# A change to a kernel

A Trainium2 kernel in Tile. Each change is traced through the code before it is run; then its result is given, and at the end why.

## The inputs

From the reference program:

~~~python
D_MODEL = 1024
BATCH = 1
SEQ = 512
DEPTH = 1
FOX_HEADS = 8
FOX_HEAD_DIM = 64
FOX_WIDTH = FOX_HEADS * FOX_HEAD_DIM
DIFF_HEADS = 4
DIFF_QK_DIM = 64
DIFF_V_DIM = 2 * DIFF_QK_DIM
DIFF_WIDTH = DIFF_HEADS * DIFF_V_DIM
BRANCH_WIDTH = 512
N_BRANCHES = 2
BLOCK_Q = 128
ROPE_THETA = 10000.0
NORM_EPS = 1e-6
SUBLN_EPS = 1e-5
SPLIT_SIZES = [
    FOX_WIDTH,
    FOX_WIDTH,
    FOX_WIDTH,
    FOX_HEADS,
    FOX_WIDTH,
    DIFF_HEADS * 2 * DIFF_QK_DIM,
    DIFF_HEADS * 2 * DIFF_QK_DIM,
    DIFF_WIDTH,
    DIFF_WIDTH,
    N_BRANCHES * D_MODEL,
]
N_IN = sum(SPLIT_SIZES)
SPLIT_POINTS = [int(v) for v in np.cumsum(SPLIT_SIZES)[:-1]]
MEM_LEN = 256
A_HEADS = 8
A_HEAD_DIM = 64
A_WIDTH = A_HEADS * A_HEAD_DIM
MOBA_BLOCK = 256
MOBA_TOPK = 3
Q_BLOCK = 128
G_HEADS = 4
G_WIDTH = D_MODEL - A_WIDTH
G_HEAD_V = G_WIDTH // G_HEADS
G_KEY_WIDTH = G_WIDTH // 2
G_HEAD_K = G_KEY_WIDTH // G_HEADS
G_GATE_RANK = 16
G_GATE_NORM = 16.0
G_CHUNK = 64
X_HEADS = 4
def setup_inputs(seed=0):
    out = dict(first_inputs(seed))
    for name, value in second_inputs(seed + 1).items():
        if name != "x":
            out[name + "_2"] = value
    return out
def setup_inputs(seed=0):
    import zlib
    import numpy as np
    out = dict(_drawn_inputs(seed))
    spreads = {}
    factors = {'b_gate_2': 3.925,
     'g_norm_2': 4.151,
     'norm_xattn_2': 8.0,
     'norm_mem_2': 8.0,
     'norm_mlp_2': 6.568}
    for name, (base, spread) in spreads.items():
        noise = np.random.default_rng([zlib.crc32(name.encode()), seed]).standard_normal(out[name].shape)
        drawn = base * np.exp(spread * noise) if base else spread * noise
        out[name] = __import__('jax').numpy.asarray(drawn.astype(out[name].dtype))
    for name, factor in factors.items():
        out[name] = (out[name] * factor).astype(out[name].dtype)
    return out
~~~

## The kernel

This version passes the check below. Parts that the changes do not touch are left out, as marked.

~~~python
import math
from bisect import bisect_right
from contextlib import ExitStack
import numpy as np
import concourse.bass as bass
import concourse.tile as tile
from concourse import mybir
from concourse._compat import with_exitstack
from concourse.masks import make_identity
F32 = mybir.dt.float32
F32R = mybir.dt.float32r
U8 = mybir.dt.uint8
# ... lines 13 to 17 left out
P = 128
T = 512
D = 1024
NT = T // P
BIG = 1e30
HUGE = 3e38
LEVELS = (64, 32, 16, 8, 4, 2, 1)
NWIN = 640
IDLE, LOG, DEPS, WR, STALL = [], [], {}, {}, []
class Event:
    def __init__(self):
        self.at = None
class Pool:
    def __init__(self, pe, pool, bufs):
        self.pe, self.pool, self.bufs, self.rings = pe, pool, bufs, {}
    def __enter__(self):
        self.tiles = self.pool.__enter__()
# ... lines 35 to 39 left out
    def tile(self, shape, dtype, **args):
        z = self.tiles.tile(shape, dtype, **args)
        self.pe.place(z, self.rings.setdefault(args.get("tag", args["name"]), []), args.get("bufs", self.bufs))
        return z
class Weave:
# ... lines 45 to 53 left out
        return Pool(self, self.tc.tile_pool(**args), args["bufs"])
    def place(self, tile, ring, bufs):
        self.catch_up()
        ring.append(ring[-bufs] if len(ring) >= bufs else np.full((2, 4, max(4096, math.prod(tile.shape[1:]))), self.floor))
        self.cells[tile.name] = ring[-1]
        self.fresh[tile.name] = (self.turns.setdefault(id(ring), [0.0]))
    def _cell(self, ap):
# ... lines 61 to 64 left out
        row = ap.ap[0][0] or math.prod(t.shape[1:])
        p0, off = divmod(ap.offset, math.prod(t.shape[1:]))
        q0, q1 = p0 // 32, (p0 + ap.ap[0][1] + 31) // 32
        c = c[:, q0:q1, off:]
        return np.lib.stride_tricks.as_strided(
            c, (2, q1 - q0, *[n for _, n in ap.ap[1:]]), (*c.strides[:2], *[8 * s for s, _ in ap.ap[1:]]))
# ... lines 71 to 92 left out
    def _trace(self, i):
# ... lines 94 to 106 left out
        turns = [self.fresh.pop(a.tensor.name) for a in outs if a.tensor.name in self.fresh]
# ... lines 108 to 144 left out
    def settle(self):
        self.catch_up()
        for z in self.order.values():
            z.sort(key=lambda x: x[:2])
            for (_, _, a), (_, _, b) in zip(z, z[1:]):
# ... lines 150 to 156 left out
    def until(self, *aps):
        self.catch_up()
        return max(0.0, max(self._cell(a)[0].max() for a in aps) + self.IN["PE"] - self.now)
    def free(self, bank):
        return self._cell(bank).max() + self.IN["PE"] if bank is not None else 0.0
    def _chain(self, cost, o, *ins):
        self.catch_up()
        i = self.nc.cur_bb.bb.instructions[-1]
        if self.last is not None:
# ... lines 166 to 179 left out
    def mm(self, o, lhsT, rhs, start, stop):
        self.nc.tensor.matmul(o, lhsT, rhs, start=start, stop=stop)
        n, m = o.free_size(), o.partition_size()
        if rhs.dtype == F32R:
            cost = max(n / 2.4, 53.0)
        else:
            cost = 4 * max(n / 2.4, 27.0)
        self._chain(cost, o, lhsT, rhs)
    def mm3(self, o, lh, ll, rh, rl, start, stop):
        self.mm(o, lh, rh, start, False)
        self.mm(o, lh, rl, False, False)
        self.mm(o, ll, rh, False, stop)
# ... lines 192 to 197 left out
    def run(self):
        while self.streams:
            soonest = None
            for item in list(self.streams):
                gen, at, ev = item
                if ev is not None:
                    if ev.at is None:
                        continue
                    at = ev.at
                if at <= self.now:
# ... lines 208 to 213 left out
                soonest = at if soonest is None else min(soonest, at)
            else:
                assert soonest is not None, "streams wait for each other"
# ... lines 217 to 220 left out
def two_block_kernel(ctx: ExitStack, tc: tile.TileContext, a: dict, out: bass.AP):
# ... lines 222 to 229 left out
    wts = ctx.enter_context(pe.pool(name="wts", bufs=4))
# ... lines 231 to 235 left out
    def bank():
        pe.catch_up()
        i = min((z for z in range(8) if z not in taken.values()), key=lambda z: (pe.free(banks[z]), given[z]))
        z = psum.tile([P, 512], F32, tag=f"b{i}", name=f"b{i}")
        taken[z.name], given[i], banks[i] = i, max(given) + 1, z[:, :]
        return z
    def room(n=1):
        pe.catch_up()
        return max(0.0, sorted(pe.free(banks[z]) for z in range(8) if z not in taken.values())[n - 1] - pe.now)
    def put(z):
        taken.pop(z.name)
# ... lines 247 to 253 left out
    def ev(name):
        return events.setdefault(name, Event())
    def done(name):
        ev(name).at = pe.now + pe.after()
    def split(h, l, src, scale=None):
        hf = h.bitcast(F32)
        if scale is None:
            nc.scalar.copy(h, src)
            nc.vector.tensor_tensor(l, src, hf, op=ALU.subtract)
        else:
            nc.scalar.activation(h, src, AF.Copy, scale=scale)
            nc.vector.scalar_tensor_tensor(l, src, scale, hf, op0=ALU.mult, op1=ALU.subtract)
    def pair(pool, shape, tag, bufs=1):
        h = pool.tile(shape, F32R, tag=tag + "_h", name=tag + "_h", bufs=bufs)
        l = pool.tile(shape, F32R, tag=tag + "_l", name=tag + "_l", bufs=bufs)
# ... lines 269 to 275 left out
    def fetch(pool, src, bufs):
        c = src.shape[1]
        raw = pool.tile([P, src.shape[0] // P * c], F32, tag="raw", name="raw", bufs=bufs)
        nc.sync.dma_start(raw.rearrange("p (k c) -> p k c", c=c), src.rearrange("(k p) c -> p k c", p=P))
        return raw
    def load_w(src):
        k, c = src.shape[0] // P, src.shape[1]
        raw = early.pop(0) if early else fetch(wts, src, 2)
        wh = wts.tile([P, k * c], F32R, tag="wh", name="wh")
        wl = wts.tile([P, k * c], F32R, tag="wl", name="wl")
        split(wh, wl, raw)
        loaded.append(tuple(z.rearrange("p (k c) -> p k c", c=c) for z in (wh, wl)))
    def ahead(n):
        while len(loaded) < n and queue:
            load_w(queue.pop(0))
    def next_w(extra=AHEAD):
        ahead(1 + extra)
        return loaded.pop(0)
    class ProjT:
        def __init__(self, srcT, src, evac, need=(), name=None, n=T):
            self.srcT, self.evac, self.need, self.name, self.n = srcT, evac, need, name, n
            self.kts = src.shape[0] // P
            cw = 1024 // self.kts
            self.blocks = [src[:, c:c + cw] for c in range(0, src.shape[1], cw)]
            self.cw = cw
            queue.extend(self.blocks)
        def part(self, acc, w, c, lo, hi):
            (xh, xl), (wh, wl) = self.srcT, w
            yield pe.until(wh, wl)
# ... lines 305 to 308 left out
        def run(self):
            for e in self.need:
                yield ev(e)
            m = 0
            for _ in self.blocks:
                w = next_w()
                for j in range(self.cw // P):
                    yield room()
                    acc = bank()
                    yield from self.part(acc, w, slice(j * P, j * P + P), 0, self.n)
                    self.evac(m, acc[:, :self.n])
                    put(acc)
                    if self.name:
                        done(self.name if len(self.blocks) * self.cw == P else f"{self.name}{m}")
                    m += 1
    class LateT:
        def __init__(self, jobs, first, last, cut):
            self.jobs, self.events, self.cut, self.held = jobs, (first, last), cut, []
        def first(self):
            for e in self.events[0]:
                yield ev(e)
            for i, j in enumerate(self.jobs):
                yield room()
                w, acc = next_w(min(AHEAD, len(self.jobs) - 1 - i)), bank()
                self.held.append((j, w, acc))
                yield from j.part(acc, w, slice(0, P), 0, self.cut)
        def rest(self):
            for e in self.events[1]:
                yield ev(e)
            for i, (j, w, acc) in enumerate(self.held):
                yield from j.part(acc, w, slice(0, P), self.cut, T)
                j.evac(0, acc)
                put(acc)
# ... lines 342 to 344 left out
    class ProjN:
        def __init__(self, srcT, src, evac, need=(), tiles=None, name=None, nt=NT, depth=2, cut=0, knead=None,
# ... lines 347 to 349 left out
            self.n = src.shape[0] // (2 * P)
# ... lines 351 to 353 left out
        def go(self, i, k, t):
            s = slice(t * P, t * P + P)
# ... lines 356 to 358 left out
        def rows(self, lo, hi):
            for i in range(lo, min(hi, self.flat)):
                if i in self.knead:
                    yield ev(self.knead[i])
                self.ws.append(next_w())
                yield pe.until(*self.ws[-1])
# ... lines 365 to 368 left out
        def first(self):
            for e in self.need:
                yield ev(e)
            yield room(self.nt)
            self.accs = [bank() for _ in range(self.nt)]
            self.ws = []
            yield from self.rows(0, self.cut)
        def rest(self):
            yield from self.rows(self.cut, self.n)
            for t in range(self.nt):
                if self.tiles:
                    yield ev(self.tiles[t])
                for i in range(self.flat, self.n):
                    if t == 0:
                        if i in self.knead:
                            yield ev(self.knead[i])
                        self.ws.append(next_w(min(AHEAD, self.n - 1 - i)))
                        yield pe.until(*self.ws[-1])
# ... lines 387 to 392 left out
                put(self.accs[t])
# ... lines 394 to 405 left out
    def thin(o, w, n, src):
        m = w.shape[2]
        for k in range(8):
            h = lambda: pe.mm(o[:m, :], w[:, k, :], src[0][:, k, :], k == 0, k == 7)
            if k == 0:
                h()
            pe.mm(o[:n, :], w[:, k, :n], src[1][:, k, :], False, False)
# ... lines 413 to 415 left out
    def sumsq(src, junk):
        ss = small.tile([P, 1], F32, tag="ss", name="ss", bufs=12)
        nc.scalar.activation(junk, src, AF.Square, scale=1.0 / 32, accum_out=ss)
        return ss
    def plus_eps(ss):
        nc.gpsimd.tensor_scalar(ss, ss, 1e-6, None, op0=ALU.add)
        return ss
# ... lines 423 to 431 left out
    def gain(pool, ap, bufs=2):
        g = pool.tile([P, D], F32, tag="gain", name="gain", bufs=bufs)
        nc.scalar.dma_start(g, ap.to_broadcast([P, D]))
        return g
    def norm_t(pool, src, g, dst, t, name, parts=None, bufs=2):
        xn = pool.tile([P, D], F32, tag="xn", name="xn", bufs=bufs)
        rs = rstd_of(parts or [sumsq(src, xn)])
        for c in (slice(0, 512), slice(512, D)):
            nc.vector.scalar_tensor_tensor(xn[:, c], src[:, c], rs, g[:, c], op0=ALU.mult, op1=ALU.mult)
        for k0 in range(0, 8, 4):
            yield pe.until(xn[:, k0 * P:(k0 + 4) * P])
            yield room()
            tp = bank()
            s = slice(t * P, t * P + P)
            for k in range(4):
                pe.transpose(tp[:, k * P:k * P + P], xn[:, (k0 + k) * P:(k0 + k + 1) * P], ident)
            split(dst[0][:, k0:k0 + 4, s], dst[1][:, k0:k0 + 4, s], tp.rearrange("p (k s) -> p k s", s=P))
            put(tp)
        done(f"{name}{t}")
    class Att:
# ... lines 452 to 455 left out
        def pts(self, j, i, nj=1, step=1, istep=0, w=P):
            return [bass.AP(z.tensor, z.offset + 384 * j + P * i, [list(z.ap[0]), [384 * step + P * istep, nj], [1, w]])
                    for z in self.ptt]
# ... lines 459 to 465 left out
        def halves(self):
            return [(c, slice(64 * c, 64 * c + 64), slice(64 - 64 * c, 128 - 64 * c)) for c in range(2)]
        def stack_q(self, src, scale):
            q = self.two("q2")
            for c, own, _ in self.halves():
                nc.scalar.activation(q[c][own, :], src[own, :], AF.Copy, scale=scale)
            for c, own, other in self.halves():
                nc.vector.scalar_tensor_tensor(q[c][other, :], src[own, :], scale, q[c][own, :].bitcast(F32),
                                               op0=ALU.mult, op1=ALU.subtract)
            return q
        def stack_k(self, src):
            k, l = self.two("k2"), self.pool.tile([P, T], F32R, tag="kl", name="kl", bufs=2)
            for c, own, _ in self.halves():
# ... lines 479 to 483 left out
        def o(self, tag="o", bufs=2):
            return self.pool.tile([P, T], F32, tag=tag, name=tag, bufs=bufs)
        def gate(self, z):
# ... lines 487 to 489 left out
            nc.vector.scalar_tensor_tensor(zg, th, 1.0, z, op0=ALU.add, op1=ALU.mult)
            return zg
        def probs(self, s, n, window):
# ... lines 493 to 496 left out
            put(s)
# ... lines 498 to 502 left out
        def transposed(self, p, i, b):
            tp = bank()
# ... lines 505 to 507 left out
            if b:
                pts = [bass.AP(z.tensor, z.offset + 2048 - 384 * i, [list(z.ap[0]), [512, i + 1], [1, P]])
                       for z in self.ptt]
            else:
                pts = self.pts(0, i, i + 1)
            split(*pts, tp[:, :(i + 1) * P].rearrange("p (j s) -> p j s", s=P))
            put(tp)
        def scores(self, q, k, c, i):
            n = (i + 1) * P
            s = bank()
            qs, own = slice(i * P, i * P + P), slice(64 * c, 64 * c + 64)
            pe.mm(s[:, :n], q[c][:, qs], k[0][c][:, :n], True, False)
            pe.mm(s[:, :n], q[c][own, qs], k[1][own, :n], False, True)
            return s, n
        def values64(self, v, h, u, b):
            part = slice(64 * (h % 2), 64 * (h % 2) + 64)
            av = bank()
            vv = [z.rearrange("p (h c) -> p h c", c=P)[:, h, :] for z in v]
            for j in range(NT):
                c = slice(j * P, T)
                ph, pl = self.row(j, b)
                if j == 0:
                    pe.mm(av, vv[0], ph, True, False)
                pe.mm(av[:64, c], vv[j][:, :64], pl, False, False)
                if j > 0:
                    pe.mm(av[:, c], vv[j], ph, False, j == NT - 1)
# ... lines 534 to 536 left out
            nc.vector.tensor_tensor(u[part, :], av[:64, :], lo[:64, :], op=ALU.add)
            put(av)
        def values128(self, v, h, b):
            av = bank()
            for j in range(NT):
                c = slice(j * P, T)
                e = slice(h * P, h * P + P)
                pe.mm3(av[:, c], v[0][:, j, e], v[1][:, j, e], *self.row(j, b), j == 0, j == NT - 1)
# ... lines 545 to 547 left out
            put(av)
            return o
        def log_sigmoid(self, zs, shape):
            nas = [self.wk("na")[:shape[0], :shape[1]] for _ in zs]
            for z, na in zip(zs, nas):
                nc.vector.scalar_tensor_tensor(na, z, -1.0, z, op0=ALU.mult, op1=ALU.min)
# ... lines 554 to 558 left out
        def head_norms(self, os, gsc, zgs, dst, k0, eps, name):
            mss, lns = [], []
            for o in os:
                sq = self.wk("sq")
                nc.scalar.activation(sq, o, AF.Square)
                sh, sl = self.wk("sqh", F32R), self.wk("sql", F32R)
                split(sh, sl, sq)
                yield pe.until(sh, sl)
                yield room()
                ms = bank()
                pe.mm(ms, ones, sh, True, False)
                pe.mm(ms, ones, sl, False, True)
                mss.append(ms)
            for ms in mss:
                lns.append(self.wk("ln"))
                nc.scalar.activation(lns[-1], ms, AF.Ln, bias=eps)
                put(ms)
            for h, (o, ln, zg) in enumerate(zip(os, lns, zgs)):
                nc.scalar.activation(ln, ln, AF.Exp, scale=-0.5)
                nc.vector.scalar_tensor_tensor(o, o, gsc, ln, op0=ALU.mult, op1=ALU.mult)
                nc.vector.tensor_tensor(o, o, zg, op=ALU.mult)
                split(dst[0][:, k0 + h, :], dst[1][:, k0 + h, :], o)
# ... lines 581 to 585 left out
    def attention(free, units, ahead_of, behind):
        pend, nxt, out, b = [], 0, None, None
        def finish():
            o, at, b, _ = out
            yield max(0.0, at - pe.now)
            for e in o.get("vneed", ()):
                yield ev(e)
            yield room()
            yield from o["out"](b) or ()
        for i, u in enumerate(units):
            while nxt < len(units) and nxt <= i + ahead_of:
                w = units[nxt]
                if nxt > i and any(ev(e).at is None or ev(e).at > pe.now for e in w["need"]):
                    break
                for e in w["need"]:
                    yield ev(e)
                yield room()
                pend.append(w["scores"]())
                nxt += 1
                yield 0
            if out is not None and (i - out[3] > behind or "out" in u):
# ... lines 607 to 609 left out
            st = pend.pop(0)
            yield pe.until(st)
            if b is None:
                while not [z for z in free if z or "keep0" not in u or ev(u["keep0"]).at]:
# ... lines 614 to 616 left out
            yield room()
# ... lines 618 to 622 left out
    def v64_evac(v):
        def f(t, acc):
            vv = v[t].rearrange("p (h c) -> p h c", c=P)
            split(vv[:, :, :64], vv[:, :, 64:], acc.rearrange("p (h c) -> p h c", c=64))
        return f
    def v128_evac(v):
        return lambda t, acc: split(v[0][:, t, :], v[1][:, t, :], acc)
# ... lines 630 to 645 left out
    with pe.pool(name="n1", bufs=2) as n1:
        xts = []
        vb = ProjN(hT, w_in[:, 3080:3592], v128_evac(v3), tiles=[f"h1_{t}" for t in range(NT)], name="vb", depth=4)
        for t in range(NT):
# ... lines 650 to 654 left out
            early.append(fetch(n1, queue[t], NT))
        warm = n1.tile([P, 1], F32, name="warm")
        nc.scalar.activation(warm, mhalf, AF.Square)
        wake = bank()
        for i in range(WAKE):
            pe.transpose(wake[:, i % 4 * P:i % 4 * P + P], ident, ident)
        put(wake)
        def first_norms():
            for t in range(NT):
# ... lines 664 to 667 left out
    vt = vpool.tile([P, NT, 1024], F32R, tag="v", name="v")
    v4 = [vt[:, t, :] for t in range(NT)]
    with pe.pool(name="a1", bufs=1) as a1:
        att = Att(a1, 4, 3, 4)
# ... lines 672 to 679 left out
        split(wfs[:, :, :8], wfs[:, :, 32:], wf)
        bf = a1.tile([8, 1], F32, name="bf")
        nc.scalar.dma_start(bf, a["b_forget"].rearrange("o h -> h o"))
        def forget():
            fs = bank()
# ... lines 685 to 688 left out
            put(fs)
# ... lines 690 to 693 left out
            nc.vector.tensor_tensor_scan(c8, one8, cs, 0.0, op0=ALU.mult, op1=ALU.add)
            nc.gpsimd.dma_start(crow, c8)
            done("crow")
        rc = a1.tile([P, T], F32, tag="wn", name="rc", bufs=2)
        nc.scalar.dma_start(rc, a["c_cos"])
        rsn = a1.tile([P, T], F32, tag="wn", name="rsn", bufs=2)
        nc.scalar.dma_start(rsn, a["c_sin"])
        lv = []
        for nm in ("lambda_q1", "lambda_k1", "lambda_q2", "lambda_k2"):
            lt = att.wk(nm)[:, :64]
            nc.scalar.dma_start(lt, a[nm].to_broadcast([P, 64]))
            lv.append(lt)
        les, sc = [], a1.tile([P, 5], F32, name="scalars")
        for i in range(2):
            ld = sc[:, i:i + 1]
            nc.vector.scalar_tensor_tensor(lv[2 * i], lv[2 * i], 1.0, lv[2 * i + 1], op0=ALU.mult, op1=ALU.mult,
# ... lines 710 to 718 left out
        nc.vector.tensor_scalar(gs, gs, 0.5 * (1.0 - lam_init), None, op0=ALU.mult)
        eps5 = sc[:, 4:5]
        nc.vector.memset(eps5, 1e-5)
        def rope_evac(store, scale=None):
            def f(n, acc):
# ... lines 724 to 727 left out
                nc.vector.tensor_tensor(raw, raw, rc, op=ALU.mult)
                nc.gpsimd.tensor_tensor(sw, sw, rsn, op=ALU.mult)
# ... lines 730 to 732 left out
        def bias_rows():
# ... lines 734 to 736 left out
            split(th, tl, tab)
            yield ev("dk0")
            for c, n in ((slice(0, 512), 2), (slice(512, NWIN), 8)):
# ... lines 740 to 746 left out
                yield pe.until(hot, far)
                yield room()
                s = bank()
                pe.mm(s[:8, :w], th, hot, True, False)
                pe.mm(s[:8, :w], tl, hot, False, True)
                nc.vector.tensor_tensor(far, s[:8, :w], far, op=ALU.add)
                put(s)
                for h in range(0, 8, n):
                    nc.gpsimd.dma_start(rows[h:h + n, :, c], far[h:h + n].unsqueeze(1).to_broadcast([n, P, w]))
# ... lines 756 to 777 left out
        def b_evac(b, m0):
            def f(n, acc):
                t = th[b, m0 + n]
                nc.vector.scalar_tensor_tensor(t, t, 1.0, acc, op0=ALU.add, op1=ALU.mult)
                if b == 0:
                    nc.gpsimd.tensor_tensor(t, t, th[1, m0 + n], op=ALU.add)
                    split(mT[0][:, m0 + n, :], mT[1][:, m0 + n, :], t, 0.5)
# ... lines 785 to 787 left out
        def branch(b, c, need=()):
            return [ProjT(sub(mixT, 4 * b, 4), w_branch[b][:, 256 * c:256 * c + 256], b_evac(b, 2 * c), need,
                          name=f"br{b}{c}_")]
# ... lines 791 to 794 left out
        def fox_unit(h, i, us={}, wns={}):
            t = h // 2
            u = {"need": [f"q{t}", f"k{t}", "crow"], "n": 128 * (i + 1), "keep0": "diff3"}
            last = slice(i * P, i * P + P)
            def scores():
                if i == NT - 1:
                    for g in ([0, 1] if h == 0 else [h + 1] if h < 7 else []):
                        wns[g] = a1.tile([P, T], F32, tag="wn", name="wn", bufs=2)
                        nc.gpsimd.dma_start(wns[g], crow[g:g + 1, :].to_broadcast([P, T]))
# ... lines 804 to 808 left out
                nc.vector.tensor_scalar(p[:, :n], p[:, :n], r, None, op0=ALU.mult)
                return p
            def out(b):
# ... lines 812 to 814 left out
                if h % 2:
                    z = us[t]
                    nc.vector.tensor_tensor(z, z, zgs[t], op=ALU.mult)
                    split(mixT[0][:, t, :], mixT[1][:, t, :], z, 0.5)
# ... lines 819 to 823 left out
        def diff_unit(h, i, os=[]):
            u = {"need": [f"dq{h}", f"dk{h}"], "n": 128 * (i + 1) + 300}
            def scores():
# ... lines 827 to 830 left out
                if i == NT - 1:
                    done(f"diffs{h}")
                (p1, r1), (p2, r2) = pr
                nc.vector.tensor_scalar(p2[:, :n], p2[:, :n], r2, lam, op0=ALU.mult, op1=ALU.mult)
                nc.vector.scalar_tensor_tensor(p1[:, :n], p1[:, :n], r1, p2[:, :n], op0=ALU.mult, op1=ALU.subtract)
# ... lines 836 to 842 left out
            if i == NT - 1:
# ... lines 844 to 846 left out
        pe.add(attention(att.free, [diff_unit(h, i) for h in range(4) for i in range(NT)], 1, 1))
        pe.add(attention(att.free, [fox_unit(h, i) for h in range(8) for i in reversed(range(NT))], 2, 1))
        pe.add(stream(jobs))
        pe.run()
    with pe.pool(name="m1", bufs=1) as m1:
# ... lines 852 to 854 left out
        ys = [m1.tile([P, D], F32, tag="y", name="y", bufs=4) for _ in range(NT)]
        xts, yss = {}, {}
        def y_norm(t, y):
            rs, ss = rstd_of(yss[t]), []
            for c in (slice(0, 512), slice(512, D)):
                nc.vector.scalar_tensor_tensor(y[:, c], y[:, c], rs, xts[t][:, c], op0=ALU.mult, op1=ALU.add)
                ss.append(sumsq(y[:, c], xts[t][:, c]))
            plus_eps(ss[0])
            yield from norm_t(m1, y, gn, hT, t, "h2_", ss)
        def y_evac(c):
            def f(t, acc):
                s = slice(512 * c, 512 * c + 512)
                ss = sumsq(acc, ys[t][:, s])
                nc.vector.tensor_tensor(ys[t][:, s], acc, gp[:, s], op=ALU.mult)
                yss.setdefault(t, []).append(ss if c else plus_eps(ss))
# ... lines 870 to 874 left out
        jobs = []
        for c in range(4):
            jobs += (gates(c, 1) + branch(1, c) if c > 1 else []) + (gates(c, 0) if c else []) + branch(0, c)
        for c in range(2):
            jobs.append(ProjN(mT, w_out[:, 512 * c:512 * c + 512], y_evac(c), knead={3: "br03_1"}, depth=4 * c))
        def gqk(t):
            return [ProjT(hT, cols2(1536, t), None, name=f"qg{t}"), ProjT(hT, cols2(1792, t), None, name=f"kg{t}")]
        gqks = gqk(0) + gqk(1)
        h2 = [f"h2_{t}" for t in range(NT)]
        late = LateT(gqks[:LATE2], h2[:2], h2[2:], 2 * P)
        pe.add(stream(jobs + [Do(late.first)]))
        pe.run()
        for t in range(NT):
            nc.sync.dma_start(x1[t * P:t * P + P, :], ys[t])
    tgs.close()
    with pe.pool(name="a2", bufs=1) as a2:
        att = Att(a2, 6, 3, 2)
        gn2 = a2.tile([P, 1], F32, name="gn2")
        nc.gpsimd.dma_start(gn2, a["g_norm_2"].rearrange("o e -> e o"))
        nc.vector.tensor_scalar(gn2, gn2, 0.5, None, op0=ALU.mult)
        eps6 = a2.tile([P, 1], F32, name="eps6")
        nc.vector.memset(eps6, 1e-6)
        msk = a2.tile([P, 9 * 64], U8, name="msk")
        for i in range(2):
            mraw = att.wk("mraw")[:, :288]
            nc.gpsimd.dma_start(mraw, a["c_lvl"][:, 288 * i:288 * i + 288])
            nc.vector.tensor_copy(msk[:, 288 * i:288 * i + 288], mraw)
        wg = att.wk("wg")[:, :P].rearrange("p (k c) -> p k c", c=16)
        nc.gpsimd.dma_start(wg, w_in2[:, 2560:2576].rearrange("(k p) c -> p k c", p=P))
        wgs = a2.tile([P, 8, 32], F32R, tag="wn", name="wgs", bufs=2)
        split(wgs[:, :, :16], wgs[:, :, 16:], wg)
        wu = att.wk("wu")[:32, :256]
        for i in range(2):
            nc.gpsimd.dma_start(wu[16 * i:16 * i + 16, :], a["w_gate_up_2"][0])
        ws = a2.tile([P, 2, 256], F32R, tag="wn", name="wus", bufs=2)
        wuh, wul = ws[:32, 0], ws[:32, 1]
        split(wuh, wul, wu)
        bg = a2.tile([P, 2], F32, name="bg")
        nc.gpsimd.dma_start(bg, a["b_gate_2"][0].rearrange("(t p) -> p t", p=P))
        qg, kg, bc, tots, tot2s, zgs = [], [], [], [], [], []
        def decays():
            keep = att.wk("keep")
            nc.vector.memset(keep, 1.0)
            nc.vector.memset(keep.rearrange("p (a b) -> p a b", b=P)[:, :, 0:1], 0.0)
            yield ev("h2_3")
            gl = bank()
            yield from thin(gl, wgs, 16, hT)
            glh, gll = att.wk("glh", F32R)[:32, :], att.wk("gll", F32R)[:32, :]
            split(glh, gll, gl[:32, :])
            put(gl)
            yield pe.until(glh, gll)
            zs = []
            for t in range(2):
                s = bank()
                c = slice(t * P, t * P + P)
                pe.mm3(s, wuh[:, c], wul[:, c], glh, gll, True, True)
                z = att.wk("za")
                nc.vector.tensor_scalar(z, s, bg[:, t:t + 1], None, op0=ALU.add)
                put(s)
                zs.append(z)
                yield 0
            att.log_sigmoid(zs, (P, T))
            for t in range(2):
                b = a2.tile([P, T], F32, name=f"bc{t}")
                nc.vector.tensor_tensor_scan(b, keep, zs[t], 0.0, op0=ALU.mult, op1=ALU.add)
                bc.append(b)
                tot = a2.tile([P, NT + 1], F32, name=f"tot{t}")
                nc.vector.tensor_scalar(tot[:, :NT], b.rearrange("p (b c) -> p b c", c=P)[:, :, P - 1], 1.0 / 16, None, op0=ALU.mult)
                tot2 = tot[:, NT:]
                nc.vector.tensor_tensor(tot2, tot[:, 0:1], tot[:, 1:2], op=ALU.add)
                tots.append(tot)
                tot2s.append(tot2)
                done(f"b{t}")
        both = {}
        def gl_evac(store, tag, t, scale):
            def f(n, acc):
                if t == 0:
                    both[tag] = att.two(tag, F32)
                z = both[tag][t]
                nc.scalar.activation(z, acc, AF.Copy, scale=scale)
# ... lines 955 to 980 stand in the diff
            split(*kqs, kq)
            yield pe.until(*[z[:, :] for z in kqs])
            for h in range(2):
                yield room()
# ... lines 985 to 1008 stand in the diff
                pend = [level(t, LEVELS[0])]
                yield from selves(t)
# ... lines 1011 to 1020 stand in the diff
            e1, e2 = att.wk("e1"), att.wk("e2")
            for i in range(NT):
                c = slice(i * P, i * P + P)
                if i % 2:
                    nc.scalar.activation(e1[:, c], b[:, c], AF.Exp, scale=1.0 / 16)
                else:
                    nc.scalar.activation(e1[:, c], b[:, c], AF.Exp, scale=-1.0 / 16, bias=tots[t][:, i:i + 1])
            r1, rq, rk = [z.rearrange("p (m u s) -> p m u s", u=2, s=P) for z in (e1, q, k)]
            nc.vector.tensor_tensor(r1[:, :, 1, :], r1[:, :, 1, :], rq[:, :, 1, :], op=ALU.mult)
            nc.gpsimd.tensor_tensor(r1[:, :, 0, :], r1[:, :, 0, :], rk[:, :, 0, :], op=ALU.mult)
            nc.scalar.activation(e2[:, 0:P], b[:, 0:P], AF.Exp, scale=-1.0 / 16, bias=tot2s[t])
            nc.scalar.activation(e2[:, P:2 * P], b[:, P:2 * P], AF.Exp, scale=-1.0 / 16, bias=tots[t][:, 1:2])
            nc.scalar.activation(e2[:, 2 * P:3 * P], b[:, 2 * P:3 * P], AF.Exp, scale=1.0 / 16)
            nc.scalar.activation(e2[:, 3 * P:], b[:, 3 * P:], AF.Exp, scale=1.0 / 16, bias=tots[t][:, 2:3])
            nc.gpsimd.tensor_tensor(e2[:, :2 * P], e2[:, :2 * P], k[:, :2 * P], op=ALU.mult)
            nc.vector.tensor_tensor(e2[:, 2 * P:], e2[:, 2 * P:], q[:, 2 * P:], op=ALU.mult)
            done(f"gla{t}")
            return e1, e2
        def gla_out():
            yield ev("levels")
            es = [across(t) for t in range(2)]
            os = []
            for h in range(4):
                t = h // 2
                e1, e2 = es[t]
                yield ev(f"gla{t}")
                while 0 not in att.free:
                    yield 300.0
                att.free.remove(0)
                part = slice(64 * (h % 2), 64 * (h % 2) + 64)
                yield room(2)
                s1, s2 = bank(), bank()
                for i in (0, 2):
# ... lines 1054 to 1060 stand in the diff
                put(s2)
                yield pe.after()
                yield ev("vg")
                yield room()
                os.append(att.values128(v3, h, 0))
                done(f"go{h}")
                yield 0
                if h % 2:
                    yield ev(f"rg{t}_1")
                    yield from att.head_norms(os[h - 1:], gn2, zgs[h - 1:h + 1], mixT, 3 + h, eps6, f"gn{t}")
        qs, ks = [], []
        def moba_unit(h, i, us={}, wns={}):
            t = h // 2
            u = {"need": [f"mq{t}", f"mk{t}"] + ["rows"] * (h + i == 0), "n": 128 * (i + 1)}
            part = slice(64 * (h % 2), 64 * (h % 2) + 64)
            def scores():
                if i == 0:
                    for g in ([0, 1] if h == 0 else [h + 1] if h < 7 else []):
                        wns[g] = a2.tile([P, T], F32, tag="wn", name="wn", bufs=2)
                        nc.gpsimd.dma_start(wns[g], bass.AP(rows.tensor, rows.offset + g * P * NWIN + 127,
                                                            [[NWIN - 1, P], [1, T]]))
                s, n = att.scores(qs[t], ks[t], h % 2, i)
                if h % 2 and i == NT - 1:
                    done(f"mobas{t}")
                p, r = att.probs(s, n, wns[h][:, T - n:])
                nc.vector.tensor_scalar(p[:, :n], p[:, :n], r, None, op0=ALU.mult)
                return p
            def out(b):
                if h % 2 == 0:
                    us[t] = att.o("mo", 1)
                att.values64(v4, h, us[t], b)
                if h % 2:
                    split(mixT[0][:, t, :], mixT[1][:, t, :], us[t])
                    done(f"moba{t}")
                    done(f"mo{t}")
            u["scores"], u["turn"] = scores, lambda p, b: att.transposed(p, i, b)
            if i == 0:
                u["keep0"] = "go3"
            if i == NT - 1:
                u["out"], u["vneed"] = out, ["mva"] + ["go3"] * (h == 1)
            return u
        def mq(t):
            need = ["gla1"] if t == 1 else [f"mobas{t - 2}"] if t > 1 else []
            return [ProjT(hT, cols2(0, t), att.q_evac(qs, -0.125), need, f"mq{t}"),
                    ProjT(hT, cols2(512, t), att.k_evac(ks), need, f"mk{t}")]
        for t in range(2):
            gqks[2 * t].evac = gl_evac(qg, "q2", t, 0.125)
            gqks[2 * t + 1].evac = gl_evac(kg, "k2", t, 1.0)
        def rg(t):
            return [ProjT(hT, cols2(2576, 2 * t, 2), lambda n, acc: zgs.append(att.gate(acc)), ["gn0"] * t, name=f"rg{t}_")]
        jobs = [Do(late.rest)] + gqks[LATE2:] + [Do(decays), ProjN(hT, w_in2[:, 2048:2560], v128_evac(v3), name="vg")] + mq(0) + rg(0) + mq(1)
        jobs += [ProjN(hT, w_in2[:, 1024:1536], v64_evac(v4), name="mva")]
        jobs += rg(1) + mq(2) + mq(3)
        out2 = [ProjN(mixT, w_out2[:, 512 * c:512 * c + 512], None, cut=0 if c else 3, depth=4 * c, kts=[4, 6, 0, 2],
                      need=["gn0", "gn1"]) for c in range(2)]
        out2[0].knead = {2: "mo1", 3: "mo3"}
        jobs.append(Do(out2[0].first))
        pe.add(attention(att.free, [moba_unit(h, i) for h in range(8) for i in range(NT)], 2, 1))
        pe.add(gla_out())
        pe.add(gla_scores())
        pe.add(stream(jobs))
        pe.run()
    vps.close()
    xres = ctx.enter_context(pe.pool(name="xres", bufs=1)).tile([P, NT, D], F32, name="xres")
    nc.gpsimd.dma_start(xres, x1.rearrange("(t p) d -> p t d", p=P))
    def add_res(pool, g, name, bufs=2):
        parts = {}
        def evac(c):
            def f(t, acc):
                y = xres[:, t, 512 * c:512 * c + 512]
                nc.vector.tensor_tensor(y, acc, y, op=ALU.add)
                ss = sumsq(y, acc)
                parts.setdefault(t, []).append(ss if c else plus_eps(ss))
                if c == 1:
                    pe.add(norm_t(pool, xres[:, t, :], g, hT, t, name, parts[t], bufs), True)
            return f
        return evac
    with ExitStack() as xa:
        x2 = xa.enter_context(pe.pool(name="x2", bufs=1))
        kx = pair(x2, [P, 8, 256], "kx")
        vx = pair(x2, [P, 2, D], "vx")
        with pe.pool(name="x2n", bufs=1) as x2n:
# ... lines 1143 to 1150 left out
            def vx_evac(c):
                def f(t, acc):
                    s = slice(512 * c, 512 * c + 512)
                    split(vx[0][:, t, s], vx[1][:, t, s], acc)
# ... lines 1155 to 1159 left out
            jobs.append(ProjT(memT, w_xkv[:, :D], lambda n, acc: split(kx[0][:, n, :], kx[1][:, n, :], acc),
# ... lines 1161 to 1166 left out
        qx, pts = {}, {}
        free = [0, 1]
        def q_evac(h):
            def f(n, acc):
                if n == 0:
                    qx[h] = pair(x2, [P, 2, T], "qx", bufs=2)
                split(qx[h][0][:, n, :], qx[h][1][:, n, :], acc, 1.0 / 16)
            return f
        def cross_unit(h, i):
            u = {"need": [f"qx{h}_1"] + [f"h3_{t}" for t in range(4)], "n": 256}
            qi = slice(i * P, i * P + P)
            def scores():
                q = qx[h]
                s = bank()
# ... lines 1181 to 1183 left out
                if i == NT - 1:
# ... lines 1185 to 1190 left out
                put(s)
                r = small.tile([P, 1], F32, tag="r", name="r")
                nc.vector.reciprocal(r, sm)
                nc.vector.tensor_scalar(p, p, r, None, op0=ALU.mult)
                return p
            def turn(p, b):
                if i == 0:
                    pts[h] = pair(x2, [P, 2, T], "ptx", bufs=2)
                pt = pts[h]
                tp = bank()
                for j in range(2):
                    pe.transpose(tp[:, j * P:j * P + P], p[:, j * P:j * P + P], ident)
                split(pt[0][:, :, qi], pt[1][:, :, qi], tp[:, :256].rearrange("p (j s) -> p j s", s=P))
                put(tp)
            def out(b):
                pt = pts[h]
                free.append(b)
                for d in range(2):
                    av = bank()
                    c = slice(256 * h + d * P, 256 * h + d * P + P)
                    for j in range(2):
                        pe.mm3(av, vx[0][:, j, c], vx[1][:, j, c], pt[0][:, j, :], pt[1][:, j, :], j == 0, j == 1)
                    split(mixT[0][:, 2 * h + d, :], mixT[1][:, 2 * h + d, :], av)
                    put(av)
                    if d == 0:
                        yield room()
# ... lines 1217 to 1219 left out
            if i == NT - 1:
                u["out"] = out
            return u
        jobs = [ProjT(hT, w_xq[:, 256 * h:256 * h + 256], q_evac(h),
                      [f"h3_{t}" for t in range(4)] + ([f"cxs{h - 2}"] if h > 1 else []), f"qx{h}_") for h in range(4)]
# ... lines 1225 to 1228 left out
        pe.add(attention(free, [cross_unit(h, i) for h in range(4) for i in range(NT)], 2, 1))
        def u_evac(m):
            def f(n, acc):
                r = relu[m % 2]
                nc.scalar.activation(r, acc, AF.Relu)
                nc.vector.tensor_tensor(r, acc, r, op=ALU.mult)
                split(uT[0][:, m, :], uT[1][:, m, :], r)
# ... lines 1236 to 1238 left out
        def up(m, s=0):
            return ProjT(hT, w_up[:, 2048 * s + P * m:2048 * s + P * m + P], u_evac(m), need=[] if s else h4,
                         name=f"u{s}_{m}")
# ... lines 1242 to 1244 left out
    with pe.pool(name="f2", bufs=1) as f2:
# ... lines 1246 to 1249 left out
        def d_evac(s, c):
            def f(t, acc):
# ... lines 1252 to 1255 left out
                ss = sumsq(y, acc)
                fin.setdefault(t, []).append(ss if c else plus_eps(ss))
                if c == 1:
                    rs = rstd_of(fin[t])
                    for q in range(2):
                        e = slice(512 * q, 512 * q + 512)
                        o = f2.tile([P, T], F32, tag="o", name="o", bufs=3)
                        nc.vector.scalar_tensor_tensor(o, xres[:, t, e], rs, gf[:, e], op0=ALU.mult, op1=ALU.mult)
# ... lines 1264 to 1274 left out
def _constants():
# ... lines 1276 to 1291 left out
    lvl = [((i > j) & ((i ^ j) >= w) & ((i ^ j) < 2 * w))[:, np.arange(P) & w > 0] for w in LEVELS] + [i == j]
# ... lines 1293 to 1298 left out
def kernel(**inputs):
# ... lines 1300 to 1303 left out
    for name, v in [(n, inputs[n]) for n in _INS] + list(_constants().items()):
        v = np.ascontiguousarray(v)
        arrays[f"in_{name}"] = v
        aps[name] = nc.dram_tensor(f"in_{name}", v.shape, mybir.dt.from_np(v.dtype), kind="ExternalInput").ap()
# ... lines 1308 to 1312 left out
~~~

## The check

Each version is built for the chip and then run in the instruction-level simulator with its race detector on. The run must end, and the outputs must be finite and agree with the reference within bounds. A version can fail by a data race, a semaphore race, a deadlock, NaN or inf, wrong values, a read of memory that it has not written, or a refusal by the build. The simulator fills memory that was never written with NaN and refuses most reads of bytes that still belong to an earlier tile. Tile gives a tile its slot at its first write; tiles of one tag take their slots in the order in which the code first writes them, while other ready work may be reordered; a deadlock over slots is found when the kernel is built.

## Change 1, to the kernel above

~~~diff
--- before.py
+++ after.py
@@ -955,26 +955,17 @@
                 store.append(z)
             return f
         ats = []
-        def put_scores(s, t, h, l=None):
-            w = LEVELS[l] if l is not None else 1
-            at = ats[t][:, T * h:T * h + T]
-            if l is None:
-                at, m, s = [z.rearrange("p (g c) -> p g c", c=P) for z in (at, msk[:, 448:], s)]
-            else:
-                at = at.rearrange("p (g m u s) -> p g m u s", g=NT, u=2, s=w)[:, :, :, 1, :]
-                m, s = [z.rearrange("p (g m s) -> p g m s", m=64 // w, s=w) for z in (msk[:, 64 * l:64 * l + 64], s[:, :256])]
-            nc.vector.copy_predicated(at, m.to_broadcast(list(s.shape)), s)
-        def blocks(t, l, dd):
-            w, ss = LEVELS[l], [bank() for _ in range(2)]
-            d4 = dd.rearrange("p (b m u s) -> p b m u s", b=NT, u=2, s=w)[:, :, :, 1, :]
-            for b in range(NT):
-                for h in range(2):
-                    part = slice(64 * h, 64 * h + 64)
-                    pe.mm(ss[h][:, 64 * b:64 * b + 64].rearrange("p (m s) -> p m s", s=w),
-                          dd[part, b * P:b * P + P], d4[part, b], True, True)
+        def blocks(t, l, keys, queries):
+            w, s = LEVELS[l], bank()
+            for i in range(NT):
+                c = slice(i * P, i * P + P)
+                pe.mm(s[:, c], keys[:, c], queries[:, c], True, True)
             for h in range(2):
-                put_scores(ss[h], t, h, l)
-                put(ss[h])
+                at = ats[2 * t + h].rearrange("p (g m u s) -> p g m u s", g=NT, u=2, s=w)[:, :, :, 1, :]
+                m = msk[:, 64 * l:64 * l + 64].rearrange("p (g m s) -> p g m s", g=1, s=w)
+                sh = s.rearrange("p (g h m s) -> p g h m s", g=NT, h=2, s=w)[:, :, h]
+                nc.vector.copy_predicated(at, m.to_broadcast(list(sh.shape)), sh)
+            put(s)
         def selves(t):
             kq, kqs = att.wk("kq"), [att.wk("kqs", F32R) for _ in range(2)]
             nc.vector.scalar_tensor_tensor(kq, kg[t], 128.0, qg[t], op0=ALU.mult, op1=ALU.mult)
@@ -985,24 +976,37 @@
                 part, s = slice(64 * h, 64 * h + 64), bank()
                 pe.mm(s, ones[part, :], kqs[0][part, :], True, False)
                 pe.mm(s, ones[part, :], kqs[1][part, :], False, True)
-                put_scores(s, t, h)
+                nc.vector.copy_predicated(ats[2 * t + h].rearrange("p (b c) -> p b c", c=P),
+                                          msk[:, 448:].rearrange("p (b c) -> p b c", b=1).to_broadcast([P, NT, P]),
+                                          s.rearrange("p (b c) -> p b c", c=P))
                 put(s)
         def level(t, w):
             q, k, b = qg[t], kg[t], bc[t]
             dd = att.wk("dd")
             b3, d3 = [z.rearrange("p (m s) -> p m s", s=2 * w) for z in (b, dd)]
-            q4, k4, d4 = [z.rearrange("p (m u s) -> p m u s", u=2, s=w) for z in (q, k, dd)]
+            k4, d4 = [z.rearrange("p (m u s) -> p m u s", u=2, s=w) for z in (k, dd)]
             nc.vector.tensor_tensor(d3, b3, b3[:, :, w - 1:w].to_broadcast([P, T // (2 * w), 2 * w]), op=ALU.subtract)
             nc.scalar.activation(d4[:, :, 1, :], d4[:, :, 1, :], AF.Exp, scale=1.0 / 16)
             nc.scalar.activation(d4[:, :, 0, :], d4[:, :, 0, :], AF.Exp, scale=-1.0 / 16)
-            nc.vector.tensor_tensor(d4[:, :, 1, :], q4[:, :, 1, :], d4[:, :, 1, :], op=ALU.mult)
+            holes.append(holes.pop(0))
+            z = holes[0]
+            for h in range(2):
+                r = slice(64 * h, 64 * h + 64)
+                zh = z.rearrange("p (g h m s) -> p g h m s", g=NT, h=2, s=w)[r, :, h]
+                q5, d5 = [y.rearrange("p (g m u s) -> p g m u s", g=NT, u=2, s=w)[r, :, :, 1, :] for y in (q, dd)]
+                nc.vector.tensor_tensor(zh, q5, d5, op=ALU.mult)
             nc.gpsimd.tensor_tensor(d4[:, :, 0, :], k4[:, :, 0, :], d4[:, :, 0, :], op=ALU.mult)
-            return dd
+            return dd, z
+        holes = []
         def gla_scores():
-            for t in range(2):
-                at = a2.tile([P, 2 * T], F32, tag="at", name="at", bufs=2)
+            for h in range(4):
+                at = a2.tile([P, T], F32, tag="at", name="at", bufs=4)
                 nc.gpsimd.memset(at, 0.0)
                 ats.append(at)
+            yield ev("b1")
+            for _ in range(2):
+                holes.append(a2.tile([P, T], F32, tag="wn", name="hole", bufs=2))
+                nc.gpsimd.memset(holes[-1], 0.0)
             for t in range(2):
                 for e in (f"qg{t}", f"kg{t}", f"b{t}"):
                     yield ev(e)
@@ -1011,10 +1015,10 @@
                 for l in range(len(LEVELS)):
                     if l + 1 < len(LEVELS):
                         pend.append(level(t, LEVELS[l + 1]))
-                    dd = pend.pop(0)
-                    yield pe.until(dd[:, :])
-                    yield room(2)
-                    blocks(t, l, dd)
+                    keys, queries = pend.pop(0)
+                    yield pe.until(keys[:, :], queries[:, :])
+                    yield room()
+                    blocks(t, l, keys, queries)
             done("levels")
         def across(t):
             q, k, b = qg[t], kg[t], bc[t]
@@ -1054,7 +1058,7 @@
                     pe.mm(s1[:, i * P:i * P + P], e1[part, i * P:i * P + P], e1[part, (i + 1) * P:(i + 2) * P], True, True)
                 for i in range(2):
                     pe.mm(s2[:, i * 256:i * 256 + 256], e2[part, i * P:i * P + P], e2[part, 2 * P:], True, True)
-                split(*att.pts(0, 0, NT, 1, 1), ats[t][:, T * (h % 2):T * (h % 2) + T].rearrange("p (b c) -> p b c", c=P))
+                split(*att.pts(0, 0, NT, 1, 1), ats[h].rearrange("p (b c) -> p b c", c=P))
                 split(*att.pts(0, 1, 2, 2, 2), s1.rearrange("p (b u c) -> p b u c", u=2, c=P)[:, :, 0, :])
                 split(*att.pts(0, 2, 2, 1, 0, 256), s2.rearrange("p (b c) -> p b c", c=256))
                 put(s1)
~~~

### Trace

1. The diff, in order.
- Hunk 1 drops `put_scores`. `blocks` takes one bank instead of two, issues four 128-column matmuls over all 128 partitions, and copies through `msk` into `ats[2 * t + h]`.
- Hunk 2, `selves`: the mask copy is written inline. `level` no longer multiplies q into `dd`, but into a hole tile `z`.
- Hunk 2, `gla_scores`: `at` goes from two [P, 1024] tiles to four [P, 512] tiles. Two [P, 512] tiles `hole` with tag `wn`, bufs 2, are allocated after event `b1` and cleared.
- Hunk 3: the loop unpacks two operands and asks for `room()` instead of `room(2)`.
- Hunk 4: `across` is unchanged, and `gla_out` reads `ats[h]`.

2. Does the full-height matmul mix the two heads? `zh` is `"p (g h m s)"` with g=4, h=2. In block g, head 0 writes rows 0-63, columns 128g to 128g+63. Head 1 writes rows 64-127, columns 128g+64 to 128g+127. The other quarter pairs come from the memset. The contraction over 128 rows for column (h, m, s) therefore sums only head h's 64 rows. At w=64, m=1; at w=8, m=8; at w=1, m=64. The h boundary is column 64 at each, so no later level writes the zero area. The heads stay apart.

3. Can zero times something large give NaN? `dd` now keeps plain `Exp` in the u=1 columns. `b` is a running sum of log sigmoids, restarted by `keep` every 128 columns. For u=1, b minus b[w-1] is at most 0 and the scale is 1/16: at most 1. For u=0 the difference is at least 0 with scale -1/16: at most 1 again. Key rows with bit w set give unwanted products, but the mask needs i > j and i^j in [w, 2w) for a query column with bit w set, which excludes them. All factors are finite.

4. Copy shapes. At w=16, `at` is [P,4,4,16] with steps 128, 32, 1; `sh` is [P,4,4,16] with steps 128, 16, 1; the mask is [P,1,4,16] broadcast to four groups. At w=1 the shapes are [P,4,64,1], at w=64 [P,4,1,64]. In `selves` the mask is [P,1,128] broadcast to [P,4,128]. VectorE reads one PSUM tensor. `q5` and `d5` start in the same quadrant, 0 or 64. The f32 matmul writes 128 columns at offsets 0, 128, 256, 384 of one 2 KiB bank. Each has `start` and `stop`; the later clears touch bits and not data, as the Trainium skill's PSUM page states, and nothing accumulates there. Legal.

5. Space and indexing. `at`: 2 × 4096 B before, 4 × 2048 B now. A hole takes 2048 B, as `wus` and the moba `wn` tile do. `ats[h]` for heads 2, 3 matches 2t+h with t=1. No growth and no wrong head.

6. Hole rotation. `holes.append(holes.pop(0))` gives hole1, hole0, hole1 and so on. Level l+1 is issued before blocks l, with the other hole; level l+2 rewrites the hole that blocks l read, after that read in code. Tile orders this write after read. No race.

7. The `wn` ring, order of first writes. `wgs` takes slot 0 and `wus` slot 1. Holes come third and fourth. Do they wait for something behind them? `yield ev("b1")` is set at the end of `decays`, after `thin(gl, wgs, ...)` and `pe.mm3(s, wuh...)` have been issued. The first two tiles can be released without the holes. That entry is closed.

8. Who takes the ring next? `moba_unit` at h=0, i=0 allocates `wns[0]` and `wns[1]` with tag `wn`, bufs 2, fifth and sixth. They need both hole slots back. A hole is released only after its last accessor, in `blocks(1, 5, ...)` or `blocks(1, 6, ...)`. Does anything keep moba's scores behind `levels`? Its need is `mq0`, `mk0`, `rows`. `mq(t)` has `need = ["gla1"] if t == 1`, but for t=0 it is `[]`. `keep0` names `go3`, but it guards the probability buffer in the turn, not `scores()`. No event orders `wns[0]` after `levels`.

9. Which comes first by the clock? Stream jobs after `decays`: `vg` is 4 × 8 × 3 matmuls of 512 columns, 96 × 213 ns, about 20 us. `mq(0)` is 2 × 24 × 213 ns, about 10 us. `gla_scores` takes PE time in between: 14 × 4 × 213 ns, about 12 us, plus `selves`. So `mk0` falls about 45 us after `decays` was issued. `gla_scores` starts only when `b1` is ready, after the log sigmoids and scans, several us later. Each level has a 512-element subtract, two activations, two 256-element products on VectorE, a GpSimd product, the matmuls and two PSUM mask copies. The VectorE work alone is about 2 us, and the chain through ScalarE is nearer 3 us. Fourteen levels and two `selves` take roughly 35 to 50 us. The two ends meet or cross, with moba likely first. The exact cost lines of `Weave` are left out.

10. What if moba's scores are issued first, say with blocks(1, 4..6) still to come? The DMA into `wns[0]` waits for hole0. `att.probs(s, n, wns[h]...)` cannot consume `s`, so moba's bank stays held, although `put(s)` in the code already offers it for reuse. `bank()` picks by estimated time, and up to three units' scores with `ahead_of` 2, then transposes, pile up on banks the same way. A later `blocks` call whose `b{i}` follows one of these waits for moba's probabilities, which wait for `wns[0]`, which waits for the hole, which waits for that same `blocks`. Tiles of one tag cannot be reordered. This is a cycle over slots.

11. In the version before, the ring held only `wgs`, `wus` and moba's windows, and `dd` was no part of it, so the interleaving was harmless. The new long-lived holes join score production to moba's windows.

12. Forecast: arithmetic, shapes and masks hold. The one structural exposure is the `wn` ring, shared by holes that live across all 14 levels and by windows that nothing printed holds back until `levels`. If moba's first scores are issued before the last levels, the build should find a slot deadlock; if the levels finish first, the version should pass. The estimate leans to overlap, without certainty.

Verdict before the run: it deadlocks (chance of passing: 41 in 100).

### Result

The version deadlocked.

~~~text
DeadlockException: Deadlock detected!
Tile wn_4833 (needed by I-4834, InstDMACopy from kernel.py::1084) is waiting for a slot of tag 'wn' (without tag= or offset=, a tile's tag is its name) of pool 'a2' (bufs=2); all of that tag's slots are held by hole_4471, hole_4473.
Tile raw_5235 (needed by I-5236, InstDMACopy from kernel.py::279) is waiting for a slot of tag 'raw' (without tag= or offset=, a tile's tag is its name) of pool 'wts' (bufs=2); all of that tag's slots are held by raw_5068, raw_5162.
If the tiles on a line above must be live at the same time, raise bufs= for their tag or give some of them another tag.
  line 1313, in kernel: with tile.TileContext(nc, schedule_with_timeline_sim=True) as tc:
~~~

## Trying a fix

Steps 8 and 10 found this: `wn_4833`, the DMA into `wns[0]` issued by I-4834, lacks a slot because `hole_4471` and `hole_4473` hold both. The line with `raw_5235` is likely the same stall reaching the weight stream. The first moba unit must wait for `levels`.

~~~diff
--- before.py
+++ after.py
@@ -1076,5 +1076,5 @@
         def moba_unit(h, i, us={}, wns={}):
             t = h // 2
-            u = {"need": [f"mq{t}", f"mk{t}"] + ["rows"] * (h + i == 0), "n": 128 * (i + 1)}
+            u = {"need": [f"mq{t}", f"mk{t}"] + ["rows", "levels"] * (h + i == 0), "n": 128 * (i + 1)}
             part = slice(64 * (h % 2), 64 * (h % 2) + 64)
             def scores():
~~~

Every access to either hole now precedes `wns[0]` in code, and later units queue behind the first. `levels` rests on `qg`, `kg` and `b` events, none of which needs moba, so no event cycle appears. No tile or byte is added. The remaining risk is the shifted interleaving: bank choices and the left-out `wk` ring could expose another slot cycle, and `raw` might have had a cause of its own. Chance of passing: 80 in 100.

The patched version passed the check.

The run confirms that the new `need` ends the deadlock in the check; the patched version was not run on a chip. The patch cures the fault and keeps the whole change, but gives up the overlap of moba's first scores with the levels. Tying `raw` to the same stall was a guess at left-out lines, though no wait on it is left. A separate tag for the holes would need 4096 B more per partition, which does not fit beside the pools open with `a2`.

## Why change 1 failed

The rule is that slots of one tag go by first write in code order, which comes from the check's text, and that a slot passes on only after the last access of the tile that holds it. So the last use of a long-lived tile must not depend on work behind a later request for its slot. Before the change the levels used no `wn` tile, and `wgs` and `wus` end in `decays`. Which link closed the cycle, a bank or engine order, the message does not name.

On a chip. The build stops while the instructions are being ordered, so no program exists and nothing reaches a chip.

The trace in hindsight. Step 8 decided it: the fifth and sixth `wn` tiles need both hole slots, and `mq(0)` has an empty `need`. Step 10 has the window wait for hole0 alone. The message lists both holes as holders, and by the rotation hole1 has its last read first, in `blocks(1, 5, ...)`, and hole0 in `blocks(1, 6, ...)`, so the first window needs either slot and not hole0's in particular.

The result settles the doubt of steps 9 and 12: the window's request does meet unreleased holes. Step 9's 45 us and 35 to 50 us were estimates, and the 35 to 50 us leaned on left-out cost lines. Step 10's return path through a `b{i}` bank remains a guess: the slot waits listed are on `wn` and `raw`. The pass of the patched version shows that the order after `levels` suffices, not which path closed the cycle.

To carry over. When a change puts a long-lived tile into an existing tag, list every later tile of that tag in all interleaved streams, and check that the last use of the long-lived one does not depend on work that waits for one of those tiles. An event that holds their first writes behind that last use is one way to make sure of it; a tag of its own for the long-lived tile is another, where there is space for it.
